# A change to a kernel

A Trainium2 kernel in Tile. Each change is traced through the code before it is run; then its result is given, and at the end why.

## The inputs

From the reference program:

~~~python
D_MODEL = 1024
BATCH = 1
SEQ = 1024
DEPTH = 1
CHUNK = 64
D_MIX = D_MODEL
D_MLSTM = D_MIX // 2
D_POOL = D_MIX - D_MLSTM
N_MLSTM_HEADS = 4
HEAD_DIM = D_MLSTM // N_MLSTM_HEADS
POOL_WINDOWS = (2, 4, 8, 16)
N_POOL_GROUPS = len(POOL_WINDOWS)
POOL_GROUP_DIM = D_POOL // N_POOL_GROUPS
CONV_WIDTH = 4
D_FF = 4 * D_MODEL
OFF_Q = 0
OFF_K = OFF_Q + D_MLSTM
OFF_V = OFF_K + D_MLSTM
OFF_G = OFF_V + D_MLSTM
OFF_O = OFF_G + 2 * N_MLSTM_HEADS
OFF_P = OFF_O + D_MLSTM
D_IN = OFF_P + D_POOL
ALPHA = (2.0 * DEPTH) ** 0.25
BETA = (8.0 * DEPTH) ** -0.25
LN_EPS = 1e-5
_first_inputs = first_inputs
_narrow_inputs = first_inputs
N_META = 16
Q_BLOCK = 128
D_CONV = 512
CONV_WIDTH_2 = 31
N_HEADS = 8
QK_NOPE = 64
QK_ROPE = 32
V_HEAD = 64
D_ATTN = N_HEADS * V_HEAD
Q_LORA = 384
KV_LORA = 256
ROPE_THETA = 10000.0
D_MIX_2 = D_CONV + D_ATTN
D_IN_2 = 2 * D_CONV + Q_LORA + KV_LORA + QK_ROPE
D_FF_2 = 2816
FFN_CONV_WIDTH = 3
EPS = 1e-6
NEG = -1e30
D_MIX_3 = 2 * D_MODEL
def setup_inputs(seed=0):
    out = dict(first_inputs(seed))
    for name, value in second_inputs(seed + 1).items():
        if name != "x":
            out[name + "_2"] = value
    for name, value in third_inputs(seed + 2).items():
        if name != "x":
            out[name + "_3"] = value
    return out
def setup_inputs(seed=0):
    import zlib
    import numpy as np
    out = dict(_drawn_inputs(seed))
    spreads = {}
    factors = {}
    for name, (base, spread) in spreads.items():
        noise = np.random.default_rng([zlib.crc32(name.encode()), seed]).standard_normal(out[name].shape)
        drawn = base * np.exp(spread * noise) if base else spread * noise
        out[name] = __import__('jax').numpy.asarray(drawn.astype(out[name].dtype))
    for name, factor in factors.items():
        out[name] = (out[name] * factor).astype(out[name].dtype)
    return out
~~~

## The kernel

This version passes the check below. Parts that the changes do not touch are left out, as marked.

~~~python
from contextlib import ExitStack
import concourse.bass as bass
import concourse.tile as tile
from concourse import mybir
from concourse._compat import with_exitstack
F32 = mybir.dt.float32
F32R = mybir.dt.float32r
U32 = mybir.dt.uint32
AF = mybir.ActivationFunctionType
ALU = mybir.AluOpType
AX = mybir.AxisListType
PSUM = bass.MemoryType.PSUM
DRAM = bass.MemoryType.DRAM
P = 128
T = 1024
D = 1024
KD = D // P
NT = T // P
ALPHA = 2.0 ** 0.25
NEG = -1e30
PCOLS = {
    "w_conv": (4, 8), "hn_g": (1, 4), "pool_scale": (1, 4), "conv_w_2": (31, 4), "conv_b_2": (1, 4), "q_norm_g_2": (1, 3),
    "kv_norm_g_2": (1, 2), "ffn_conv_w_2": (3, 44), "ffn_conv_b_2": (1, 44), "b_norm_g_3": (1, 8),
}
PC_AT, PC_N = {}, 0
for _n, (_j, _k) in PCOLS.items():
    PC_AT[_n] = PC_N
    PC_N += _j * _k
class Core:
    def __init__(self, ctx, tc, io):
        self.tc, self.nc, self.io = tc, tc.nc, io
        nc = self.nc
        ec = ctx.enter_context
        self.const = ec(tc.tile_pool(name="const", bufs=1))
        self.ring = ec(tc.tile_pool(name="ring", bufs=3))
        self.small = ec(tc.tile_pool(name="small", bufs=8))
        self.mm = ec(tc.tile_pool(name="mm", bufs=5, space=PSUM))
        self.aux = ec(tc.tile_pool(name="aux", bufs=3, space=PSUM))
        self.dram = ec(tc.tile_pool(name="spill", bufs=1, space=DRAM))
        self.ident = self.const.tile([P, P], F32, name="ident")
        nc.sync.dma_start(self.ident, io["c_ident"])
        self.pc = self.const.tile([P, PC_N], F32, name="pc")
        nc.sync.dma_start(self.pc, io["pcols"])
    def pool(self, name, bufs=1, side="left"):
        g = self.tc.tile_pool(name=name, bufs=bufs, side=side, reuse_waits="tile")
        return g, g.__enter__()
    def close(self, g):
        g.__exit__(None, None, None)
    def pmm(self, n=512):
        return self.mm.tile([P, n], F32, tag="mm", name="pmm")
    def paux(self, n=512):
        return self.aux.tile([P, n], F32, tag="aux", name="paux")
    def split(self, hi, lo, src, hi_eng="act"):
        if hi_eng == "act":
            self.nc.scalar.activation(out=hi, in_=src, func=AF.Copy)
        else:
            self.nc.vector.tensor_copy(hi, src)
        self.nc.vector.tensor_tensor(out=lo, in0=src, in1=hi.bitcast(F32), op=ALU.subtract)
    def weight(self, ap, shape, pool=None, tag="w", bufs=None):
        pool = pool or self.ring
        raw = self.ring.tile(shape, F32, tag="raw", name="raw")
        self.nc.sync.dma_start(raw, ap)
        hi = pool.tile(shape, F32R, tag=tag + "hi", name=tag + "hi", bufs=bufs)
        lo = pool.tile(shape, F32R, tag=tag + "lo", name=tag + "lo", bufs=bufs)
        self.split(hi, lo, raw)
        return hi, lo
    def wcols(self, w, c0, n=P, k0=0, kn=KD, **kw):
        ap = w[k0 * P:(k0 + kn) * P, c0:c0 + n].rearrange("(k p) m -> p k m", p=P)
        return self.weight(ap, [P, kn, n], **kw)
    def mm3(self, out, lw, rw, first, last):
        mm = self.nc.tensor.matmul
        mm(out, lw[0], rw[0], start=first, stop=False)
        mm(out, lw[0], rw[1], start=False, stop=False)
        mm(out, lw[1], rw[0], start=False, stop=last)
    def tm4(self, xs, w, c0, cols=((0, P), (P, P), (2 * P, P), (3 * P, P))):
        ps = [self.pmm() for _ in cols]
        nk = len(xs)
        for j in range(nk // 2):
            wt = self.wcols(w, c0, 512, 2 * j, 2)
            for p, (o, n) in zip(ps, cols):
                for k in (2 * j, 2 * j + 1):
                    self.mm3(p[:n], [a[:, o:o + n] for a in xs[k]], [a[:, k % 2, :] for a in wt], k == 0, k == nk - 1)
        return ps
    def rstd(self, var, eps, n=1, scale=1.0):
        nc = self.nc
        rows = var.shape[0]
        v = self.small.tile([P, n], F32, tag=f"rv{n}", name="rv", bufs=6 if n == 1 else 2)[:rows]
        y = self.small.tile([P, n], F32, tag=f"ry{n}", name="ry", bufs=6 if n == 1 else 2)[:rows]
        t = self.small.tile([P, n], F32, tag=f"rt{n}", name="rt", bufs=6 if n == 1 else 2)[:rows]
        r = self.small.tile([P, n], F32, tag=f"rr{n}", name="rr", bufs=6 if n == 1 else 2)[:rows]
        nc.vector.tensor_scalar(out=v, in0=var, scalar1=scale, scalar2=eps, op0=ALU.mult, op1=ALU.add)
        nc.scalar.activation(out=t, in_=v, func=AF.Ln)
        nc.scalar.activation(out=y, in_=t, func=AF.Exp, scale=-0.5)
        if n == 1:
            nc.vector.scalar_tensor_tensor(out=t, in0=y, scalar=v, in1=y, op0=ALU.mult, op1=ALU.mult)
        else:
            nc.vector.tensor_tensor(out=t, in0=y, in1=v, op=ALU.mult)
            nc.vector.tensor_tensor(out=t, in0=t, in1=y, op=ALU.mult)
        nc.vector.tensor_scalar(out=t, in0=t, scalar1=-0.5, scalar2=1.5, op0=ALU.mult, op1=ALU.add)
        nc.vector.tensor_tensor(out=r, in0=y, in1=t, op=ALU.mult)
        return r
    def stats(self, src, n):
        nc = self.nc
        rows = src.shape[0]
        k = (n + 511) // 512
        st = self.small.tile([P, k, 6], F32, tag=f"st{k}", name="st", bufs=4)[:rows]
        mv = self.small.tile([P, 2], F32, tag="mv", name="mv")[:rows]
        for j in range(k):
            nc.vector.bn_stats(out=st[:, j], in_=src[:, j * 512:min(n, j * 512 + 512)])
        nc.vector.bn_aggr(out=mv, in_=st)
        return mv
    def bcast(self, pool, name, n=D, bufs=1):
        t = pool.tile([P, n], F32, tag="bc_" + name, name="bc_" + name, bufs=bufs)
        self.nc.sync.dma_start(t, self.io[name].partition_broadcast(P))
        return t
    def pcol(self, name):
        j, k = PCOLS[name]
        v = self.pc[:, PC_AT[name]:PC_AT[name] + j * k]
        return v.rearrange("p (j k) -> p j k", j=j) if j > 1 else v
    def transposes(self, src, k0, n, rows=P):
        ps = self.aux.tile([P, 4, P], F32, tag="aux", name="ptr")
        for j in range(n):
            self.nc.tensor.transpose(ps[:, j, :], src[:, (k0 + j) * P:(k0 + j + 1) * P], self.ident)
        return ps
def block1(c, x_ap, emit):
    nc, io, tc = c.nc, c.io, c.tc
    H, CH, NCH = 4, 64, 8
    HT = 512
    QS = 128.0 ** -0.5
    spill = [c.dram.tile([P, D], F32, name=f"x1_{t}", tag=f"x1_{t}") for t in range(NT)]
    pools = []
    def pool(*a, **k):
        g, p = c.pool(*a, **k)
        pools.append(g)
        return p
    xp = pool("xp", 9)
    qkp = pool("qkp", 8)
    vp = pool("vp", 4)
    op = pool("op", 2)
    mlp = pool("mlp", 2)
    tp = pool("tp", 11)
    mixp = pool("mixp", 8)
    xrp = pool("xrp", 3)
    cp = pool("cp1", 1)
    mask = cp.tile([P, P], F32, name="mask")
    nc.sync.dma_start(mask, io["c_blk"])
    sel = cp.tile([64, 8, P], F32, name="sel")
    nc.sync.dma_start(sel, io["c_sel"])
    wconv, hng, psc = c.pcol("w_conv"), c.pcol("hn_g"), c.pcol("pool_scale")
    wpool = cp.tile([P, 4, P], F32, name="wpool")
    nc.sync.dma_start(wpool, io["w_pool"].rearrange("g c d -> c g d"))
    pinv = cp.tile([P, 4, 16], F32, name="pinv")
    nc.sync.dma_start(pinv, io["c_pinv"].partition_broadcast(P))
    bg = cp.tile([64, 1], F32, name="bg")
# ... lines 155 to 158 left out
    b1 = c.bcast(cp, "ln1_b")
    nc.vector.tensor_scalar(out=g1, in0=g1, scalar1=ALPHA, scalar2=None, op0=ALU.mult)
    nc.vector.tensor_scalar(out=b1, in0=b1, scalar1=ALPHA, scalar2=None, op0=ALU.mult)
    rows_r = cp.tile([64, HT], F32, name="rows_r")
    rows_c = cp.tile([P, HT], F32, name="rows_c")
    nc.vector.memset(rows_r, 0.0)
    nc.vector.memset(rows_c, 0.0)
    rows_o = cp.tile([64, NCH], F32, name="rows_o")
    nc.vector.memset(rows_o, 0.0)
    mrow = cp.tile([4, 17], F32, name="mrow")
    nc.vector.memset(mrow, 0.0)
    qk_hist = cp.tile([P, 8, 3], F32, name="qk_hist")
    nc.vector.memset(qk_hist, 0.0)
    p_hist = cp.tile([P, 4, 15], F32, name="p_hist")
    nc.vector.memset(p_hist, 0.0)
    state = {}
    zero = cp.tile([P, P + 1], F32, name="zero")
    nc.vector.memset(zero, 0.0)
    def tmp(shape, name):
        return tp.tile(shape, F32, tag="t", name=name)
    def load_x(t):
        xt = xrp.tile([P, D], F32, tag="r", name="xt", bufs=4)
        nc.sync.dma_start(xt, x_ap[t * P:(t + 1) * P, :])
        return xt
    def make_x(hf):
        xs = []
        for kp in range(4):
            xs.append(tuple(xp.tile([P, 2, HT], F32R, tag="x", name="x") for _ in range(2)))
        for tt in range(4):
            xt = load_x(hf * 4 + tt)
            for g in range(2):
                ps = c.transposes(xt, 4 * g, 4)
                for j in range(2):
                    hi, lo = xs[2 * g + j]
                    c.split(hi[:, :, tt * P:(tt + 1) * P], lo[:, :, tt * P:(tt + 1) * P], ps[:, 2 * j:2 * j + 2, :])
        return [tuple(xs[k // 2][s][:, k % 2, :] for s in range(2)) for k in range(KD)]
    def fm(x, c0, n=P, w=None):
        wt = c.wcols(io["w_in"] if w is None else w, c0, n)
        ps = c.pmm()
        for k in range(KD):
            c.mm3(ps[:n], [a[:, k, :] for a in wt], x[k], k == 0, k == KD - 1)
        return ps
    def gates(hf, x):
        ps = fm(x, 0, 64, io["w_gate"])
        def row(nm, bufs=2):
            return tmp([P, NCH, CH], "row" + nm)[0:4]
        def flat(t):
            return t.rearrange("p c l -> p (c l)")
# ... lines 207 to 209 left out
        nc.scalar.activation(out=flat(ab), in_=flat(fr), func=AF.Abs)
        nc.scalar.activation(out=flat(ab), in_=flat(ab), func=AF.Exp, scale=-1.0)
        nc.scalar.activation(out=flat(ab), in_=flat(ab), func=AF.Ln, bias=1.0)
        nc.vector.scalar_tensor_tensor(out=flat(lf), in0=flat(fr), scalar=0.0, in1=flat(ab), op0=ALU.min, op1=ALU.subtract)
        def running(t, opk, nm):
            for s in (1, 2, 4, 8, 16, 32):
                o = row(nm)
                nc.vector.tensor_tensor(out=o[:, :, s:], in0=t[:, :, s:], in1=t[:, :, :CH - s], op=opk)
                nc.vector.tensor_copy(o[:, :, :s], t[:, :, :s])
                t = o
            return t
        a = running(lf, ALU.add, "a")
        b = rows_c[0:4].rearrange("p (c l) -> p c l", c=NCH)
        nc.vector.tensor_tensor(out=b, in0=ir, in1=a, op=ALU.subtract)
        cm = running(b, ALU.max, "b")
        sm = mlp.tile([4, 5, NCH], F32, tag="sm", name="sm")
        gs, ml, gm, so, ge = (sm[:, j, :] for j in range(5))
        nc.vector.tensor_copy(gs, a[:, :, CH - 1])
        nc.vector.tensor_tensor(out=ml, in0=gs, in1=cm[:, :, CH - 1], op=ALU.add)
        o = hf * NCH
        for j in range(NCH):
            nc.vector.scalar_tensor_tensor(
                out=mrow[:, o + j + 1:o + j + 2], in0=gs[:, j:j + 1], scalar=mrow[:, o + j:o + j + 1],
                in1=ml[:, j:j + 1], op0=ALU.add, op1=ALU.max)
        mp, mn = mrow[:, o:o + NCH], mrow[:, o + 1:o + NCH + 1]
        nc.vector.tensor_tensor(out=ge, in0=gs, in1=mn, op=ALU.subtract)
        nc.vector.tensor_tensor(out=so, in0=ge, in1=mp, op=ALU.add)
        nc.scalar.activation(out=rows_o[0:4], in_=so, func=AF.Exp)
        def wide(v):
            return v.unsqueeze(2).to_broadcast([4, NCH, CH])
# ... lines 240 to 242 left out
        nc.vector.tensor_tensor(out=t1, in0=wide(mp), in1=mu, op=ALU.subtract)
        nc.scalar.activation(out=rows_r[32:36], in_=flat(t1), func=AF.Exp)
        nc.vector.tensor_tensor(out=t2, in0=a, in1=mu, op=ALU.add)
        nc.scalar.activation(out=rows_c[64:68], in_=flat(t2), func=AF.Exp, scale=-1.0)
        nc.vector.tensor_tensor(out=t3, in0=b, in1=wide(ge), op=ALU.add)
        nc.scalar.activation(out=rows_c[32:36], in_=flat(t3), func=AF.Exp)
        cols = mlp.tile([P, 4, 3, 4], F32, tag="cols", name="cols")
        pt = c.transposes(rows_c, 0, 4)
        nc.vector.tensor_copy(cols, pt[:, :, 0:96].rearrange("p t (q r) -> p t q r", q=3)[:, :, :, 0:4])
        return cols
    def qk_tile(x, m):
        ps = fm(x, m * P)
# ... lines 255 to 258 left out
        nc.vector.tensor_copy(qk_hist[:, m, :], u[:, HT:HT + 3])
        nc.scalar.activation(out=y, in_=ps, func=AF.Copy, scale=wconv[:, 3, m:m + 1])
        for j in range(3):
            nc.vector.scalar_tensor_tensor(
                out=y, in0=u[:, j:j + HT], scalar=wconv[:, j, m:m + 1], in1=y, op0=ALU.mult, op1=ALU.add)
        r = qkp.tile([P, HT], F32, tag="qk", name="qk")
        nc.scalar.activation(out=r, in_=y, func=AF.Silu)
        return r
    def v_tiles(x):
        vs = [vp.tile([P, H, P + 1], F32, tag="v", name="v") for _ in range(4)]
        for tt, ps in enumerate(c.tm4(x, io["w_in"], 1024)):
            nc.scalar.activation(out=vs[tt][:, :, 0:P], in_=ps.rearrange("p (h d) -> p h d", h=H), func=AF.Copy)
            nc.gpsimd.memset(vs[tt][:, :, P:P + 1], 1.0)
        return vs
    def o_tile(x, h):
        ps = fm(x, 1544 + h * P)
        r = op.tile([P, HT], F32, tag="o", name="o")
        nc.scalar.activation(out=r, in_=ps, func=AF.Sigmoid)
        return r
    def p_tile(hf, x, g):
        ps = fm(x, 2056 + g * P)
# ... lines 280 to 285 left out
        for _ in range(g + 1):
            n = tmp([P, 15 + HT], "ps")
            nc.vector.tensor_tensor(out=n[:, 2 * w - 1:], in0=s[:, 2 * w - 1:], in1=s[:, w - 1:15 + HT - w], op=ALU.add)
            s, w = n, 2 * w
        d = tmp([P, HT], "d")
        nc.vector.scalar_tensor_tensor(out=d, in0=s[:, 15:], scalar=1.0 / win, in1=pd[:, 15:], op0=ALU.mult, op1=ALU.subtract)
        if hf == 0:
            nc.vector.tensor_tensor(out=s[:, 15:31], in0=s[:, 15:31], in1=pinv[:, g, :], op=ALU.mult)
            nc.vector.tensor_tensor(out=d[:, 0:16], in0=s[:, 15:31], in1=pd[:, 15:31], op=ALU.subtract)
        py = c.paux()
        nc.tensor.matmul(py, wpool[:, g, :], d, start=True, stop=True)
        return mix_split(py, psc[:, g:g + 1])
    def mix_split(ps, scale):
        hi = mixp.tile([P, HT], F32R, tag="mhi", name="mhi")
        lo = mixp.tile([P, HT], F32R, tag="mlo", name="mlo")
        nc.scalar.activation(out=hi, in_=ps, func=AF.Copy, scale=scale)
        nc.vector.scalar_tensor_tensor(out=lo, in0=ps, scalar=scale, in1=hi.bitcast(F32), op0=ALU.mult, op1=ALU.subtract)
        return hi, lo
    def head(hf, h, q, k, vs, cols, so):
        mu, si = c.paux(), c.paux()
        nc.tensor.matmul(mu, sel[:, h, :], rows_r, start=True, stop=True)
        pt = tmp([P, 4, P], "pt")
        for t in range(4):
            b = cols[:, t, 0, h:h + 1]
            nc.vector.tensor_scalar(out=pt[:, t, :], in0=mu[:, t * P:(t + 1) * P], scalar1=b, scalar2=b, op0=ALU.max, op1=ALU.subtract)
        nc.scalar.activation(out=pt, in_=pt, func=AF.Exp, scale=-1.0)
        nc.vector.scalar_tensor_tensor(
            out=pt, in0=pt, scalar=QS, in1=mask.unsqueeze(1).to_broadcast([P, 4, P]), op0=ALU.mult, op1=ALU.mult)
        sc = c.paux()
        for t in range(4):
            nc.tensor.matmul(sc[:, t * P:(t + 1) * P], k[:, t * P:(t + 1) * P], q[:, t * P:(t + 1) * P], start=True, stop=True)
# ... lines 317 to 323 left out
        for t in range(4):
            nc.vector.tensor_scalar(out=ks[:, t, :], in0=kt[:, t, :], scalar1=cols[:, t, 1, h:h + 1], scalar2=None, op0=ALU.mult)
        hn = tmp([P, 4, P + 1], "hn")
        st = mlp.tile([P, 4, 6], F32, tag="hst", name="hst")
        mv = mlp.tile([P, 4, 2], F32, tag="hmv", name="hmv")
        for t in range(4):
            num = c.paux(P + 1)
            pairs = []
            for e in range(2):
# ... lines 333 to 335 left out
                if hf == 1 and j == NCH - 1:
                    continue
                ds = c.paux(P + 1)
                nc.tensor.matmul(ds, ks[e * CH:(e + 1) * CH, t, :], vs[t][e * CH:(e + 1) * CH, h, :], start=True, stop=True)
                s_out = mlp.tile([P, P + 1], F32, tag=f"state{h}", name="state", bufs=3)
                if s_in is zero:
                    nc.vector.tensor_copy(s_out, ds)
                else:
                    nc.vector.scalar_tensor_tensor(out=s_out, in0=s_in, scalar=so[:, h, j:j + 1], in1=ds, op0=ALU.mult, op1=ALU.add)
                state[h] = s_out
            nc.tensor.matmul(num, w[:, t, :], vs[t][:, h, :], start=True, stop=False)
# ... lines 347 to 352 left out
        sm = mlp.tile([P, 4, 4], F32, tag="hsm", name="hsm")
        dd, rr, r2, sc4 = (sm[:, j, :] for j in range(4))
        nc.vector.scalar_tensor_tensor(out=dd, in0=hn[:, :, P], scalar=-1.0, in1=hn[:, :, P], op0=ALU.mult, op1=ALU.max)
        nc.vector.tensor_tensor(out=dd, in0=dd, in1=cols[:, :, 2, h], op=ALU.max)
        nc.vector.reciprocal(out=rr, in_=dd)
        nc.vector.tensor_tensor(out=r2, in0=rr, in1=rr, op=ALU.mult)
        nc.vector.tensor_tensor(out=r2, in0=r2, in1=mv[:, :, 1], op=ALU.mult)
        rs = c.rstd(r2, 1e-5, 4)
        nc.vector.tensor_tensor(out=sc4, in0=rr, in1=rs, op=ALU.mult)
        for t in range(4):
            nc.vector.tensor_scalar(
                out=hn[:, t, 0:P], in0=hn[:, t, 0:P], scalar1=mv[:, t, 0:1], scalar2=sc4[:, t:t + 1], op0=ALU.subtract, op1=ALU.mult)
        ps = c.aux.tile([P, 4, P], F32, tag="aux", name="ptr")
        for t in range(4):
            nc.tensor.transpose(ps[:, t, :], hn[:, t, 0:P], c.ident)
        y = tmp([P, HT], "yh")
        nc.vector.tensor_scalar(out=y, in0=ps.rearrange("p t l -> p (t l)"), scalar1=hng[:, h:h + 1], scalar2=None, op0=ALU.mult)
        return y
    def gate_mix(y, o):
        nc.vector.tensor_tensor(out=y, in0=y, in1=o, op=ALU.mult)
        hi = mixp.tile([P, HT], F32R, tag="mhi", name="mhi")
        lo = mixp.tile([P, HT], F32R, tag="mlo", name="mlo")
        c.split(hi, lo, y)
        return hi, lo
    def chunk_decays():
        ps = c.paux()
        for h in range(H):
            nc.tensor.matmul(ps[:, h * NCH:(h + 1) * NCH], sel[:, h, :], rows_o, start=True, stop=True)
        so = mlp.tile([P, H, NCH], F32, tag="so", name="so")
        nc.vector.tensor_copy(so, ps[:, 0:H * NCH].rearrange("p (h n) -> p h n", h=H))
        return so
    def w_out(hf, mix):
        r = []
        for half in range(2):
            for tt, ps in enumerate(c.tm4(mix, io["w_out"], half * 512)):
                if half == 0:
                    r.append(xrp.tile([P, D], F32, tag="r", name="r", bufs=4))
                    nc.sync.dma_start(r[tt], x_ap[(hf * 4 + tt) * P:(hf * 4 + tt + 1) * P, :])
                v = r[tt][:, half * 512:half * 512 + 512]
                nc.vector.scalar_tensor_tensor(out=v, in0=v, scalar=ALPHA, in1=ps, op0=ALU.mult, op1=ALU.add)
                if half == 1:
                    layer_norm(c, r[tt], g1, b1, 1e-5)
                    nc.sync.dma_start(spill[hf * 4 + tt], r[tt])
    mixes = []
    for hf in range(2):
        x = make_x(hf)
        cols = gates(hf, x)
        so = chunk_decays()
        qk = [qk_tile(x, m) for m in (0, 4, 1, 5, 2, 6, 3, 7)]
# ... lines 402 to 405 left out
        for g in range(H):
            o = o_tile(x, g)
            y_p.append(p_tile(hf, x, g))
            y_m.append(gate_mix(head(hf, g, qk[2 * g], qk[2 * g + 1], vs, cols, so), o))
        mixes.append(y_m + y_p)
    w_out(1, mixes[1])
# ... lines 412 to 414 left out
def layer_norm(c, r, g, b, eps):
    nc = c.nc
    mv = c.stats(r, D)
    rs = c.rstd(mv[:, 1:2], eps)
    nc.vector.scalar_tensor_tensor(out=r, in0=r, scalar=mv[:, 0:1], in1=g, op0=ALU.subtract, op1=ALU.mult)
    nc.vector.scalar_tensor_tensor(out=r, in0=r, scalar=rs, in1=b, op0=ALU.mult, op1=ALU.add)
def ff1(c, spill, emit):
    nc, io = c.nc, c.io
# ... lines 423 to 430 left out
    acc = [accp.tile([P, D], F32, tag=f"acc{t}", name=f"acc{t}") for t in range(NT)]
    xt = [[tuple(xtp.tile([P, 4, 512], F32R, tag=f"x{hf}{g}{s}", name="x1t") for s in range(2)) for g in range(2)] for hf in range(2)]
    for t in range(NT):
        nc.sync.dma_start(acc[t], spill[t])
        hf, tt = divmod(t, 4)
        for g in range(2):
            ps = c.transposes(acc[t], 4 * g, 4)
            hi, lo = (a[:, :, tt * P:(tt + 1) * P] for a in xt[hf][g])
            nc.scalar.activation(out=hi, in_=ps, func=AF.Copy, scale=1.0 / ALPHA)
            nc.vector.scalar_tensor_tensor(
                out=lo, in0=ps, scalar=1.0 / ALPHA, in1=hi.bitcast(F32), op0=ALU.mult, op1=ALU.subtract)
    NG = 16
    GK = 2
    def up(g):
        hs = []
        for i in range(GK):
            wt = c.wcols(io["w_ff1"], (g * GK + i) * P)
            hi = hp.tile([P, T], F32R, tag=f"hhi{i}", name="hhi")
            lo = hp.tile([P, T], F32R, tag=f"hlo{i}", name="hlo")
            for hf in range(2):
                ps = c.pmm()
                for k in range(KD):
                    c.mm3(ps, [a[:, k, :] for a in wt], [a[:, k % 4, :] for a in xt[hf][k // 4]], k == 0, k == KD - 1)
                r = tp.tile([P, 512], F32, tag="r", name="r")
# ... lines 455 to 460 left out
    def down(g, hs):
        ws = [c.wcols(io["w_ff2"], 0, D, g * GK + i, 1, pool=wp, tag="w2") for i in range(GK)]
        for t in range(NT):
            for half in range(2):
                ps = c.pmm()
                s = slice(half * 512, half * 512 + 512)
                for i in range(GK):
                    c.mm3(ps, [a[:, t * P:(t + 1) * P] for a in hs[i]], [a[:, 0, s] for a in ws[i]], i == 0, i == GK - 1)
                nc.vector.tensor_tensor(out=acc[t][:, s], in0=acc[t][:, s], in1=ps, op=ALU.add)
    hs = up(0)
    for g in range(NG):
        nxt = up(g + 1) if g + 1 < NG else None
        down(g, hs)
        hs = nxt
    c.close(gx)
    def room(nm):
        return hp.tile([P, D], F32, tag={"g": "hlo0", "m": "hhi0", "n": "hhi1"}[nm], name=nm)
    emit(None, None, room)
    for t in range(NT):
        layer_norm(c, acc[t], g2, b2, 1e-5)
# ... lines 481 to 483 left out
NM = 16
L = T + NM
GROUPS = ((0, 348), (348, 346), (694, 346))
EPS = 1e-6
class Block2:
    def __init__(self, c):
        self.c = c
    def start(self, room):
        c = self.c
        nc, io = c.nc, c.io
        self.ghn, hn = c.pool("hn", 1)
        self.hn = tuple(hn.tile([P, KD, L], F32R, tag=f"hn{s}", name="hn") for s in range(2))
        self.res = [c.dram.tile([P, D], F32, name=f"x2_{t}", tag=f"x2_{t}") for t in range(NT)]
        self.g = room("g")
        nc.sync.dma_start(self.g, io["mix_norm_g_2"].partition_broadcast(P))
        m = room("m")
        nc.vector.memset(m, 0.0)
        nc.sync.dma_start(m[0:NM], io["meta_tokens_2"])
        self.norm(m, NM, 0, room)
    def take(self, t, tile_, room):
        if t is None:
            return self.start(room)
        self.c.nc.sync.dma_start(self.res[t], tile_)
        self.norm(tile_, P, NM + t * P, room)
    def norm(self, src, rows, c0, room):
        c = self.c
        n = room("n")
        to_fm(c, rms(c, src, n, self.g), self.hn, c0, rows)
def rms(c, src, n, g, d=D):
    nc = c.nc
    ss = c.small.tile([P, 1], F32, tag="ss", name="ss")
    nc.scalar.activation(out=n, in_=src, func=AF.Square, accum_out=ss)
    rs = c.rstd(ss, EPS, scale=1.0 / d)
    nc.vector.scalar_tensor_tensor(out=n, in0=src, scalar=rs, in1=g, op0=ALU.mult, op1=ALU.mult)
    return n
def to_fm(c, src, dst, c0, rows=P, k0=0, nk=KD):
    for g in range(nk // 4):
        ps = c.transposes(src, 4 * g, 4)
        k = k0 + 4 * g
        hi, lo = (a[:, k:k + 4, c0:c0 + rows] for a in dst)
        c.split(hi, lo, ps[:, :, 0:rows])
def block2(b2, emit):
    c = b2.c
    nc, io, tc = c.nc, c.io, c.tc
    NH = 8
    SC = 96.0 ** -0.5
    mm = nc.tensor.matmul
    hn = b2.hn
    gc, cp = c.pool("c2", 1, side="right")
    tab = cp.tile([P, L], F32, name="tab")
    nc.sync.dma_start(tab, io["c_rope"])
    ones = cp.tile([P, P], F32, name="ones")
    nc.vector.memset(ones, 1.0)
    rep = cp.tile([P, P], F32, name="rep")
    nc.sync.dma_start(rep, io["c_rep"])
    bd = cp.tile([P, NH, 64], F32, name="bd")
# ... lines 540 to 545 left out
    qscale = cp.tile([P, NT + 1], F32, name="qscale")
# ... lines 547 to 550 left out
    TILES = [(0, NM)] + [(NM + i * P, P) for i in range(NT)]
    def fm(w, c0, k, x, evac):
        wt = c.wcols(w, c0, P, 0, k)
        for o, n in GROUPS:
            ps = c.pmm()
            for i in range(k):
                c.mm3(ps[:, :n], [a[:, i, :] for a in wt], [a[:, i, o:o + n] for a in x], i == 0, i == k - 1)
            evac(o, n, ps[:, :n])
    def temp():
        return tp.tile([P, 348], F32, tag="t", name="t")
    us = []
    for j in range(4):
        sg = {}
        def ev_gate(o, n, ps):
            sg[o] = temp()[:, :n]
            nc.scalar.activation(out=sg[o], in_=ps, func=AF.Sigmoid)
        u = up.tile([P, 30 + L], F32, tag="ua", name="u")
        nc.gpsimd.memset(u[:, 0:30], 0.0)
        def ev_a(o, n, ps):
            nc.vector.tensor_tensor(out=u[:, 30 + o:30 + o + n], in0=ps, in1=sg[o], op=ALU.mult)
# ... lines 571 to 574 left out
    def taps():
        for j in range(4):
            acc = up.tile([P, L], F32, tag="ua", name="cacc")
            nc.vector.tensor_scalar(
                out=acc, in0=us[j][:, 0:L], scalar1=cw[:, 0, j:j + 1], scalar2=cb[:, j:j + 1], op0=ALU.mult, op1=ALU.add)
            yield
            for i in range(1, 31):
                nc.vector.scalar_tensor_tensor(
                    out=acc, in0=us[j][:, i:i + L], scalar=cw[:, i, j:j + 1], in1=acc, op0=ALU.mult, op1=ALU.add)
                yield
            accs.append(acc)
    bg = taps()
    def pull(n):
        for _ in range(n):
            if next(bg, 1) == 1:
                return
    ckv = [ckp.tile([P, L], F32, tag="s", name="ckv", bufs=2) for _ in range(2)]
    sums = [c.paux() for _ in GROUPS]
    for j in range(2):
        def ev(o, n, ps):
            nc.scalar.activation(out=ckv[j][:, o:o + n], in_=ps, func=AF.Copy)
            sq = temp()[:, :n]
            nc.scalar.activation(out=sq, in_=ps, func=AF.Square)
            i = [g[0] for g in GROUPS].index(o)
            mm(sums[i][:, :n], ones, sq, start=j == 0, stop=j == 1)
        fm(io["w_in_2"], 1408 + j * P, KD, hn, ev)
        pull(8)
    ckh = ckp.tile([P, 2, L], F32R, name="ckh")
    ckl = ckp.tile([P, 2, L], F32R, name="ckl")
    for (o, n), ps in zip(GROUPS, sums):
        v, y, t = (temp()[:, :n] for _ in range(3))
        nc.vector.tensor_scalar(out=v, in0=ps[:, :n], scalar1=1.0 / 256, scalar2=EPS, op0=ALU.mult, op1=ALU.add)
        nc.scalar.activation(out=t, in_=v, func=AF.Ln)
        nc.scalar.activation(out=y, in_=t, func=AF.Exp, scale=-0.5)
        nc.vector.tensor_tensor(out=t, in0=y, in1=v, op=ALU.mult)
        nc.vector.tensor_tensor(out=t, in0=t, in1=y, op=ALU.mult)
        nc.vector.tensor_scalar(out=t, in0=t, scalar1=-0.5, scalar2=1.5, op0=ALU.mult, op1=ALU.add)
        nc.vector.tensor_tensor(out=v, in0=y, in1=t, op=ALU.mult)
        for j in range(2):
# ... lines 614 to 616 left out
    krt = ckp.tile([P, L], F32, name="krt")
    def ev_kr(o, n, ps):
        nc.vector.tensor_tensor(out=krt[64:128, o:o + n], in0=ps[64:128], in1=tab[64:128, o:o + n], op=ALU.mult)
        krs = temp()[64:96, :n]
        nc.scalar.activation(out=krs, in_=krt[96:128, o:o + n], func=AF.Copy)
        nc.vector.tensor_tensor(out=krt[64:96, o:o + n], in0=krt[64:96, o:o + n], in1=krs, op=ALU.add)
    fm(io["w_kr"], 0, KD, hn, ev_kr)
    pull(8)
    cqh = cqp.tile([P, 3, L], F32R, name="cqh")
    cql = cqp.tile([P, 3, L], F32R, name="cql")
    ssq = c.paux()
    for j in range(3):
        sq = ckp.tile([P, L], F32, tag="s", name="sq", bufs=2)
        def ev(o, n, ps):
            g = qg[:, j:j + 1]
            nc.scalar.activation(out=cqh[:, j, o:o + n], in_=ps, func=AF.Copy, scale=g)
            nc.vector.scalar_tensor_tensor(
                out=cql[:, j, o:o + n], in0=ps, scalar=g, in1=cqh[:, j, o:o + n].bitcast(F32), op0=ALU.mult, op1=ALU.subtract)
            nc.scalar.activation(out=sq[:, o:o + n], in_=ps, func=AF.Square)
        fm(io["w_in_2"], 1024 + j * P, KD, hn, ev)
        for i, (o, n) in enumerate(TILES):
            mm(ssq[:, 2 * i:2 * i + 2], sq[:, o:o + P], ones[:, 0:2], start=j == 0 and i == 0, stop=j == 2 and i == NT)
        pull(8)
    nc.vector.memset(qscale, 1.0)
    sv = c.small.tile([P, NT + 1], F32, tag="sv", name="sv", bufs=1)
# ... lines 642 to 644 left out
    rq = c.rstd(sv, EPS, NT + 1, 1.0 / 384)
    nc.vector.tensor_scalar(out=qscale, in0=rq, scalar1=SC, scalar2=None, op0=ALU.mult)
    c.close(b2.ghn)
    gkk, kp = c.pool("kf", 1)
    kf = [kp.tile([P, L], F32, name=f"kf{h}") for h in range(NH)]
    vt = [kp.tile([P, 512], F32, name=f"vt{i}") for i in range(NT)]
    vm = kp.tile([P, 512], F32, name="vm")
    vbd = kp.tile([P, NH, 64], F32, name="vbd")
# ... lines 653 to 657 left out
        def ev(o, n, ps):
            nc.scalar.activation(out=kf[2 * j][0:64, o:o + n], in_=ps[0:64], func=AF.Copy)
            nc.scalar.activation(out=kf[2 * j + 1][0:64, o:o + n], in_=ps[64:128], func=AF.Copy)
# ... lines 661 to 663 left out
    for i, (o, n) in enumerate(TILES):
        ps = c.pmm()
        for k in range(2):
            c.mm3(ps[:n], [a[:, k, o:o + n] for a in ckv_hl], [a[:, k, :] for a in wv], k == 0, k == 1)
        if i == 0:
            nc.vector.memset(vm, 0.0)
            nc.scalar.activation(out=vm[:NM], in_=ps[:NM], func=AF.Copy)
        else:
            nc.scalar.activation(out=vt[i - 1], in_=ps, func=AF.Copy)
    ps = c.paux()
    mm(ps, rep, vm, start=True, stop=True)
    nc.vector.tensor_tensor(out=vbd, in0=ps.rearrange("p (h d) -> p h d", h=NH), in1=bd, op=ALU.mult)
    c.close(gk)
    gqf, qp = c.pool("qf", 1)
    qf = [qp.tile([P, L], F32, name=f"qf{h}") for h in range(NH)]
    for h in range(NH):
        def ev(o, n, ps):
            nc.vector.tensor_tensor(out=qf[h][:, o:o + n], in0=ps, in1=tab[:, o:o + n], op=ALU.mult)
# ... lines 682 to 688 left out
    mix_d = [c.dram.tile([P, D], F32, name=f"mix_{t}", tag=f"mix_{t}") for t in range(NT + 1)]
    def conv_norm(i):
        o, n = TILES[i]
        ps = c.paux()
        for j in range(4):
            nc.tensor.transpose(ps[:n, j * P:(j + 1) * P], accs[j][:, o:o + n], c.ident)
        y = op.tile([P, 512], F32, name=f"ctok{i}")
        mv = c.stats(ps[:n], 512)
        rs = c.rstd(mv[:, 1:2], EPS)
        nc.vector.scalar_tensor_tensor(out=y[:n], in0=ps[:n], scalar=mv[:, 0:1], in1=lng[:n], op0=ALU.subtract, op1=ALU.mult)
        nc.vector.scalar_tensor_tensor(out=y[:n], in0=y[:n], scalar=rs, in1=lnb[:n], op0=ALU.mult, op1=ALU.add)
        ctok.append(y)
    def conv_out(i):
        o, n = TILES[i]
        y = ctok[i]
        t = c.ring.tile([P, 512], F32, tag="wlo", name="t")
        ss = c.small.tile([P, 1], F32, tag="ss", name="ss")
        nc.scalar.activation(out=t[:n], in_=y[:n], func=AF.Square, accum_out=ss[:n])
        rs = c.rstd(ss[:n], EPS, scale=1.0 / 512)
        nc.vector.scalar_tensor_tensor(out=y[:n], in0=y[:n], scalar=rs, in1=cog[:n], op0=ALU.mult, op1=ALU.mult)
        nc.sync.dma_start(mix_d[i][:n, 0:512], y[:n])
    def attention(i):
        o, n = TILES[i]
        nk = i * P
        qs = qscale[:n, i:i + 1]
        sm = c.paux(P)
        for h in range(NH):
            mm(sm[:n, h * NM:(h + 1) * NM], qf[h][:, o:o + n], kf[h][:, 0:NM], start=True, stop=True)
        smv = sm[:n].rearrange("p (h k) -> p h k", h=NH)
        mx = sp.tile([P, NH, 3], F32, tag="mx", name="mx")[:n]
        nmx = sp.tile([P, 2, NH], F32, tag="nmx", name="nmx")[:n]
        den = sp.tile([P, NH, 3], F32, tag="den", name="den")[:n]
        nc.vector.memset(den, 0.0)
        nc.vector.tensor_reduce(out=mx[:, :, 0], in_=smv, axis=AX.X, op=ALU.max)
        ops = c.paux()
        nb = (nk + 511) // 512
        for h in range(NH):
            banks = []
            for b in range(nb):
                w = min(512, nk - b * 512)
                ps = c.pmm()
                mm(ps[:, :w], qf[h][:, o:o + n], kf[h][:, NM + b * 512:NM + b * 512 + w], start=True, stop=True)
                if b == nb - 1:
                    nc.vector.memset(ps[0:64, w - 64:w], NEG)
# ... lines 733 to 736 left out
            for b, (ps, w) in enumerate(banks):
                p = c.ring.tile([P, 512], F32, tag="raw", name="p")
                nc.scalar.activation(
                    out=p[:, :w], in_=ps[:, :w], func=AF.Exp, scale=qs, bias=nmx[:, 1, h:h + 1], accum_out=den[:, h, b + 1:b + 2])
                pt = c.pmm()
                for j in range(w // P):
                    nc.tensor.transpose(pt[:, j * P:(j + 1) * P], p[:, j * P:(j + 1) * P], c.ident)
                pts = c.ring.tile([P, 512], F32, tag="whi", name="pts")
                if (h + b) % 2:
                    nc.scalar.activation(out=pts[:, :w], in_=pt[:, :w], func=AF.Copy)
                else:
                    nc.vector.tensor_copy(pts[:, :w], pt[:, :w])
                for j in range(w // P):
                    mm(ops[:, h * 64:(h + 1) * 64], pts[:, j * P:(j + 1) * P], vt[b * 4 + j][:, h * 64:(h + 1) * 64],
                       start=h == 0 and b == 0 and j == 0, stop=False)
        pm = sp.tile([P, P], F32, tag="pm", name="pm")
# ... lines 753 to 757 left out
        nc.vector.tensor_tensor(out=pmv, in0=smv, in1=nmx[:, 0, :].unsqueeze(2).to_broadcast([n, NH, NM]), op=ALU.subtract)
        nc.scalar.activation(out=pm[:n], in_=pm[:n], func=AF.Exp, scale=qs)
        nc.vector.tensor_reduce(out=den[:, :, 0], in_=pmv, axis=AX.X, op=ALU.add)
        pt = c.paux(P)
        nc.tensor.transpose(pt, pm, c.ident)
        pms = sp.tile([P, P], F32, tag="pms", name="pms")
        nc.vector.tensor_copy(pms, pt)
        mm(ops[:n], pms[:, :n], vbd.rearrange("p h d -> p (h d)"), start=nb == 0, stop=True)
        rd = sp.tile([P, NH], F32, tag="rd", name="rd")[:n]
        nc.vector.tensor_reduce(out=rd, in_=den, axis=AX.X, op=ALU.add)
        nc.vector.reciprocal(out=rd, in_=rd)
        y = sp.tile([P, 512], F32, tag="y", name="y")
        t = c.ring.tile([P, 512], F32, tag="wlo", name="t")
# ... lines 771 to 773 left out
        ss = c.small.tile([P, 1], F32, tag="ss", name="ss")
        nc.scalar.activation(out=t[:n], in_=y[:n], func=AF.Square, accum_out=ss[:n])
        rs = c.rstd(ss[:n], EPS, scale=1.0 / 512)
        nc.vector.scalar_tensor_tensor(out=y[:n], in0=y[:n], scalar=rs, in1=aog[:n], op0=ALU.mult, op1=ALU.mult)
        nc.sync.dma_start(mix_d[i][:n, 512:D], y[:n])
# ... lines 779 to 790 left out
    LF = T + 2
    gn, np_ = c.pool("n2", 1)
    n2 = tuple(np_.tile([P, KD, LF], F32R, tag=f"n2{s}", name="n2") for s in range(2))
# ... lines 794 to 796 left out
    spill = [c.dram.tile([P, D], F32, name=f"h2_{t}", tag=f"h2_{t}") for t in range(NT)]
    mix = [mp.tile([P, KD, NM + 4 * P], F32R, tag=f"m{s}", name="mix") for s in range(2)]
    for half in range(2):
        lo_t = 0 if half == 0 else 5
        tiles = TILES[lo_t:lo_t + (5 if half == 0 else 4)]
        base = tiles[0][0]
        for j, (o, n) in enumerate(tiles):
            z = rp.tile([P, D], F32, tag="n", name="z", bufs=2)
# ... lines 805 to 807 left out
            to_fm(c, z, mix, o - base, n)
        cols = [(o - base, n) for o, n in tiles]
        r = []
        for ch in range(2):
            xs = [tuple(a[:, k, :] for a in mix) for k in range(KD)]
            for j, ps in enumerate(c.tm4(xs, io["w_out_2"], ch * 512, cols)):
                n = tiles[j][1]
                if ch == 0:
                    r.append(rp.tile([P, D], F32, tag="r", name="r", bufs=5))
                    nc.sync.dma_start(r[j][:n], io["meta_tokens_2"] if lo_t + j == 0 else b2.res[lo_t + j - 1])
                v = r[j][:n, ch * 512:ch * 512 + 512]
                nc.vector.tensor_tensor(out=v, in0=v, in1=ps[:n], op=ALU.add)
                if ch == 1:
                    t = lo_t + j - 1
                    nt = rp.tile([P, D], F32, tag="n", name="n", bufs=2)
# ... lines 823 to 835 left out
def rms_rows(c, src, n, g, rows, d=D):
    nc = c.nc
    ss = c.small.tile([P, 1], F32, tag="ss", name="ss")
    nc.scalar.activation(out=n[:rows], in_=src[:rows], func=AF.Square, accum_out=ss[:rows])
    rs = c.rstd(ss[:rows], EPS, scale=1.0 / d)
    nc.vector.scalar_tensor_tensor(out=n[:rows], in0=src[:rows], scalar=rs, in1=g[:rows], op0=ALU.mult, op1=ALU.mult)
def ffn2(c, n2, gn, spill, emit):
    nc, io = c.nc, c.io
    NF = 22
    LF = T + 2
    FG = ((0, 342), (342, 342), (684, 342))
# ... lines 847 to 850 left out
    acc = [accp.tile([P, D], F32, tag=f"acc{t}", name=f"acc{t}") for t in range(NT)]
# ... lines 852 to 854 left out
    def half(m):
        wt = c.wcols(io["w_ffn_up_2"], m * P)
        x = tp.tile([P, LF], F32, tag="x", name="x")
        y = tp.tile([P, T], F32, tag="y", name="y")
# ... lines 859 to 868 left out
    def up(m):
        g = half(m)
        nc.scalar.activation(out=g, in_=g, func=AF.Silu)
        v = half(NF + m)
        nc.vector.tensor_tensor(out=v, in0=v, in1=g, op=ALU.mult)
        hi = hp.tile([P, T], F32R, tag="hhi", name="hhi")
        lo = hp.tile([P, T], F32R, tag="hlo", name="hlo")
        c.split(hi, lo, v)
        return hi, lo
    def down(m, h):
        w = c.wcols(io["w_ffn_down_2"], 0, D, m, 1, pool=wp, tag="w2")
        for t in range(NT):
            for half_ in range(2):
                ps = c.pmm()
                s = slice(half_ * 512, half_ * 512 + 512)
                c.mm3(ps, [a[:, t * P:(t + 1) * P] for a in h], [a[:, 0, s] for a in w], True, True)
                nc.vector.tensor_tensor(out=acc[t][:, s], in0=acc[t][:, s], in1=ps, op=ALU.add)
# ... lines 886 to 891 left out
    def room(nm):
        return tp.tile([P, D], F32, tag="x", name="n") if nm == "n" else hp.tile([P, D], F32, tag="hlo", name=nm)
    fg = hp.tile([P, D], F32, tag="hhi", name="fg")
    nc.sync.dma_start(fg, io["final_norm_g_2"].partition_broadcast(P))
    emit(None, None, room)
    for t in range(NT):
        n = tp.tile([P, D], F32, tag="y", name="xf")
# ... lines 899 to 902 left out
class Block3:
    def __init__(self, c):
        self.c = c
    def take(self, t, tile_, room):
        c = self.c
        nc = c.nc
        if t is None:
            self.gh, hp = c.pool("h3", 1)
            self.h = tuple(hp.tile([P, KD, T], F32R, tag=f"h3{s}", name="h3") for s in range(2))
            self.res = [c.dram.tile([P, D], F32, name=f"x3_{t}", tag=f"x3_{t}") for t in range(NT)]
            self.g = room("g")
            nc.sync.dma_start(self.g, c.io["pre_norm_g_3"].partition_broadcast(P))
            return
        nc.sync.dma_start(self.res[t], tile_)
        to_fm(c, rms(c, tile_, room("n"), self.g), self.h, t * P)
def block3(b3, out):
    c = b3.c
    nc, io = c.nc, c.io
    mm = nc.tensor.matmul
    hT = b3.h
    W = io["w_in_3"]
    G, NH, HT = 8, 4, 512
    KM = 16
    QS = 128.0 ** -0.5
    gc, cp = c.pool("c3", 1, side="right")
    tri = cp.tile([P, P], F32, name="tri")
    nc.sync.dma_start(tri, io["c_tri"])
    blk = cp.tile([P, P], U32, name="blk")
    nc.sync.dma_start(blk, io["c_blk"].bitcast(U32))
    ws = cp.tile([P, G, P], F32, name="ws")
# ... lines 933 to 935 left out
    bs = cp.tile([P, G, P], F32, name="bs")
    nc.sync.dma_start(bs, io["a_b_s_3"].partition_broadcast(P))
    bng = c.pcol("b_norm_g_3")
    vn_d = [c.dram.tile([P, D], F32, name=f"vn{t}", tag=f"vn{t}") for t in range(NT)]
    la_d = [c.dram.tile([P, 512], F32, name=f"la{t}", tag=f"la{t}") for t in range(NT)]
    mix_d = [[c.dram.tile([P, HT], F32, name=f"mx{k}_{hf}", tag=f"mx{k}_{hf}") for hf in range(2)] for k in range(KM)]
    def fm(c0, n, evac, w=W):
        wt = c.wcols(w, c0, n)
        for hf in range(2):
            ps = c.pmm()
            s = slice(hf * HT, hf * HT + HT)
            for k in range(KD):
                c.mm3(ps[:n], [a[:, k, :] for a in wt], [a[:, k, s] for a in hT], k == 0, k == KD - 1)
            evac(hf, s, ps[:n])
    gt, tp = c.pool("v3", 2, side="right")
    wa2 = tp.tile([P, 512], F32, name="wa2", bufs=1)
# ... lines 952 to 954 left out
    blr = tp.tile([P, T], F32, tag="blr", name="blr", bufs=1)
    nc.gpsimd.memset(blr, 0.0)
    nc.gpsimd.memset(blr[32:33], 1.0)
    def ev_lr(hf, s, ps):
        nc.scalar.activation(out=blr[0:16, s], in_=ps, func=AF.Copy)
    fm(6144, 16, ev_lr)
    for t in range(NT):
        ps = c.paux()
        mm(ps, blr[:, t * P:(t + 1) * P], wa2, start=True, stop=True)
        e = tp.tile([P, 512], F32, tag="e", name="e")
# ... lines 965 to 970 left out
    for th in range(2):
        v = [tp.tile([P, D], F32, tag="v", name="v", bufs=5) for _ in range(4)]
# ... lines 973 to 983 left out
    scz = [vp.tile([P, 4, P], F32, name=f"scz{i}") for i in range(2)]
    for z in scz:
        nc.gpsimd.memset(z, 0.0)
    zero = vp.tile([P, 256], F32, name="zero")
    nc.gpsimd.memset(zero, 0.0)
    def sgu(g):
        u = tp.tile([P, T], F32, tag="u", name="u")
        sg = tp.tile([P, T], F32, tag="sg", name="sg", bufs=1)
        vn = tp.tile([P, NT, P], F32, tag="vn", name="vn", bufs=1)
        for t in range(NT):
            nc.sync.dma_start(vn[:, t, :], vn_d[t][:, g * P:(g + 1) * P])
        def ev_u(hf, s, ps):
            nc.scalar.activation(out=u[:, s], in_=ps, func=AF.Gelu)
        def ev_g(hf, s, ps):
            nc.scalar.activation(out=sg[:, s], in_=ps, func=AF.Silu)
        fm(g * P, P, ev_u)
        fm(2048 + g * P, P, ev_g)
        for hf in range(2):
# ... lines 1002 to 1005 left out
            e = tp.tile([P, 4, P], F32, tag="e", name="e", bufs=1)
# ... lines 1007 to 1011 left out
    def tmp(nm):
        return sp.tile([P, HT], F32, tag="t", name=nm)
    def ch3(t):
        return t.rearrange("p (c l) -> p c l", l=64)
    def products(h):
        q, k, v, sg = {}, {}, [], {}
        def ev_q(hf, s, ps):
            q[hf] = vp.tile([P, HT], F32, tag="q", name="q", bufs=3)
            nc.scalar.activation(out=q[hf], in_=ps, func=AF.Copy, scale=QS)
        def ev_k(hf, s, ps):
            k[hf] = vp.tile([P, HT], F32, tag="k", name="k", bufs=3)
            nc.scalar.activation(out=k[hf], in_=ps, func=AF.Copy)
# ... lines 1024 to 1026 left out
        for t in range(NT):
# ... lines 1028 to 1030 left out
            v.append(vp.tile([P, 256], F32, tag="v", name="v", bufs=10))
            nc.scalar.activation(out=v[t], in_=ps[:, 0:256], func=AF.Copy)
        for j in range(2):
            def ev_sg(hf, s, ps):
                sg[hf, j] = vp.tile([P, HT], F32, tag="sg", name="sg", bufs=4)
                nc.scalar.activation(out=sg[hf, j], in_=ps, func=AF.Silu)
            fm(5120 + h * 256 + j * P, P, ev_sg)
        return q, k, v, sg
    def gla(h, q, k, v, sg):
        la = vp.tile([P, NT, P], F32, tag="la", name="la", bufs=1)
# ... lines 1041 to 1043 left out
        for hf in range(2):
# ... lines 1045 to 1047 left out
            ends = vp.tile([P, 3, 8], F32, tag="ends", name="ends", bufs=2)
# ... lines 1049 to 1051 left out
            def wide(i):
                return ends[:, i, :].unsqueeze(2).to_broadcast([P, 8, 64])
# ... lines 1054 to 1074 left out
            ss = vp.tile([P, 4], F32, tag="ss", name="ss", bufs=2)
            os = []
            for t in range(4):
                vv = v[hf * 4 + t]
                pairs = []
                for e in range(2):
# ... lines 1081 to 1085 left out
                    s2 = vp.tile([P, 256], F32, tag="state", name="state", bufs=4)
# ... lines 1087 to 1097 left out
                ov = vp.tile([P, 256], F32, tag="ov", name="ov", bufs=5)
# ... lines 1099 to 1104 left out
            for j in range(2):
                pt = c.aux.tile([P, 4, P], F32, tag="aux", name="ptr")
# ... lines 1107 to 1123 left out
    for hf in range(2):
        xs = []
        for k2 in range(KM // 2):
            hi = mp.tile([P, 2, HT], F32R, tag=f"hi{k2}", name="hi")
            lo = mp.tile([P, 2, HT], F32R, tag=f"lo{k2}", name="lo")
            raw = c.ring.tile([P, 2, HT], F32, tag="raw", name="mraw")
# ... lines 1130 to 1133 left out
        y = [yp.tile([P, D], F32, tag="y", name="y", bufs=5) for _ in range(4)]
        for ch in range(2):
            for tt, ps in enumerate(c.tm4(xs, io["w_out_3"], ch * 512)):
                nc.scalar.activation(out=y[tt][:, ch * 512:ch * 512 + 512], in_=ps, func=AF.Copy)
                if ch:
                    t = hf * 4 + tt
                    xr = yp.tile([P, D], F32, tag="xr", name="xr", bufs=2)
                    nc.sync.dma_start(xr, b3.res[t])
                    n = yp.tile([P, D], F32, tag="n", name="n", bufs=1)
# ... lines 1143 to 1148 left out
def kernel_body(ctx: ExitStack, tc: tile.TileContext, io: dict, out: bass.AP, only=None):
    c = Core(ctx, tc, io)
    nc = c.nc
    def store(t, a, room):
        if t is not None:
            nc.sync.dma_start(out[t * P:(t + 1) * P, :], a)
    def feed(take):
        g, hp = c.pool("hpx", 2, side="right")
        def room(nm):
            return hp.tile([P, D], F32, tag=nm, name=nm)
        take(None, None, room)
        for t in range(NT):
            a = hp.tile([P, D], F32, tag="a", name="a")
            nc.sync.dma_start(a, io["x"][t * P:(t + 1) * P, :])
            take(t, a, room)
        c.close(g)
# ... lines 1165 to 1233 left out
def kernel(**inputs):
# ... lines 1235 to 1239 left out
    for name, a in lay_out(inputs).items():
        arrays[f"in_{name}_dram"] = a
        io[name] = nc.dram_tensor(f"in_{name}_dram", a.shape, mybir.dt.from_np(a.dtype), kind="ExternalInput").ap()
    out = nc.dram_tensor("out_0_dram", (T, D), F32, kind="ExternalOutput").ap()
# ... lines 1244 to 1248 left out
~~~

## The check

Each version is built for the chip and then run in the instruction-level simulator with its race detector on. The run must end, and the outputs must be finite and agree with the reference within bounds. A version can fail by a data race, a semaphore race, a deadlock, NaN or inf, wrong values, a read of memory that it has not written, or a refusal by the build. The simulator fills memory that was never written with NaN and refuses most reads of bytes that still belong to an earlier tile. Tile gives a tile its slot at its first write; tiles of one tag take their slots in the order in which the code first writes them, while other ready work may be reordered; a deadlock over slots is found when the kernel is built. The race detector takes semaphore waits and drains, with what follows from them, as order. Queue order serves between TensorE's matmuls and transposes, except in the row-tile case below; on another engine it does not order a compute instruction's write after an earlier compute instruction's read, whatever the distance. It also counts as data races, when nothing orders them, two engines on one PSUM bank and 32-partition quadrant, reads included; two matmuls from different row tiles of one tiling mode into one bank and quadrant; and two Pool instructions in which different Q7 cores both read or both write the same 16 partitions, the cores being counted from each operand's start partition. A wait on an engine's compute instruction covers its earlier compute instructions. Most reads of SBUF or PSUM bytes last written under another tensor's name are refused, padding included.

## Change 1, to the kernel above

~~~diff
--- before.py
+++ after.py
@@ -6,6 +6,7 @@
 F32 = mybir.dt.float32
 F32R = mybir.dt.float32r
 U32 = mybir.dt.uint32
+I32 = mybir.dt.int32
 AF = mybir.ActivationFunctionType
 ALU = mybir.AluOpType
 AX = mybir.AxisListType
@@ -34,8 +35,8 @@
         self.const = ec(tc.tile_pool(name="const", bufs=1))
         self.ring = ec(tc.tile_pool(name="ring", bufs=3))
         self.small = ec(tc.tile_pool(name="small", bufs=8))
-        self.mm = ec(tc.tile_pool(name="mm", bufs=5, space=PSUM))
-        self.aux = ec(tc.tile_pool(name="aux", bufs=3, space=PSUM))
+        self.mm = ec(tc.tile_pool(name="mm", bufs=4, space=PSUM))
+        self.aux = ec(tc.tile_pool(name="aux", bufs=4, space=PSUM))
         self.dram = ec(tc.tile_pool(name="spill", bufs=1, space=DRAM))
         self.ident = self.const.tile([P, P], F32, name="ident")
         nc.sync.dma_start(self.ident, io["c_ident"])
@@ -84,21 +85,19 @@
     def rstd(self, var, eps, n=1, scale=1.0):
         nc = self.nc
         rows = var.shape[0]
-        v = self.small.tile([P, n], F32, tag=f"rv{n}", name="rv", bufs=6 if n == 1 else 2)[:rows]
-        y = self.small.tile([P, n], F32, tag=f"ry{n}", name="ry", bufs=6 if n == 1 else 2)[:rows]
-        t = self.small.tile([P, n], F32, tag=f"rt{n}", name="rt", bufs=6 if n == 1 else 2)[:rows]
-        r = self.small.tile([P, n], F32, tag=f"rr{n}", name="rr", bufs=6 if n == 1 else 2)[:rows]
+        v, h, t, y = (self.small.tile([P, n], F32, tag=f"r{i}{n}", name=f"r{i}", bufs=4 if n == 1 else 2)[:rows] for i in "vhty")
         nc.vector.tensor_scalar(out=v, in0=var, scalar1=scale, scalar2=eps, op0=ALU.mult, op1=ALU.add)
-        nc.scalar.activation(out=t, in_=v, func=AF.Ln)
-        nc.scalar.activation(out=y, in_=t, func=AF.Exp, scale=-0.5)
-        if n == 1:
-            nc.vector.scalar_tensor_tensor(out=t, in0=y, scalar=v, in1=y, op0=ALU.mult, op1=ALU.mult)
-        else:
-            nc.vector.tensor_tensor(out=t, in0=y, in1=v, op=ALU.mult)
-            nc.vector.tensor_tensor(out=t, in0=t, in1=y, op=ALU.mult)
-        nc.vector.tensor_scalar(out=t, in0=t, scalar1=-0.5, scalar2=1.5, op0=ALU.mult, op1=ALU.add)
-        nc.vector.tensor_tensor(out=r, in0=y, in1=t, op=ALU.mult)
-        return r
+        nc.vector.tensor_scalar(
+            out=y.bitcast(I32), in0=v.bitcast(I32), scalar1=-0.5, scalar2=float(0x5F3759DF), op0=ALU.mult, op1=ALU.add)
+        nc.vector.tensor_scalar(out=h, in0=v, scalar1=-0.5, scalar2=None, op0=ALU.mult)
+        for _ in range(3):
+            if n == 1:
+                nc.vector.scalar_tensor_tensor(out=t, in0=y, scalar=h, in1=y, op0=ALU.mult, op1=ALU.mult)
+            else:
+                nc.vector.tensor_tensor(out=t, in0=y, in1=y, op=ALU.mult)
+                nc.vector.tensor_tensor(out=t, in0=t, in1=h, op=ALU.mult)
+            nc.vector.scalar_tensor_tensor(out=y, in0=t, scalar=1.5, in1=y, op0=ALU.add, op1=ALU.mult)
+        return y
     def stats(self, src, n):
         nc = self.nc
         rows = src.shape[0]
~~~

### Trace

1. The diff, in order.
   - A name `I32` is added.
   - `self.mm` goes from 5 to 4 PSUM slots and `self.aux` from 3 to 4. This touches tags "mm" and "aux", one bank per slot.
   - `rstd` allocates `v, h, t, y` under tags `rv/rh/rt/ry` plus `n`, with 4 slots at n == 1 (was 6) and 2 otherwise. Tag `rr` goes and `rh` arrives.
   - Ln and Exp on ScalarE, with one Newton step, are replaced by an int32 seed and three Newton steps on VectorE. `y` is returned in place of `r`.

2. PSUM space. `pmm` gives [P, 512] F32 = 2048 bytes, one bank. 4 + 4 = 8 banks, where it was 5 + 3 = 8. All 8 banks exist, so space is fine.

3. SBUF space in `small`. At n == 1 there were 4 tags × 6 slots and now there are 4 × 4. At n = 4 and n = 9 there are still 4 tags × 2 slots. The pool does not grow.

4. Seed arithmetic: does an integer operand with a fractional scalar give the right bits? VectorE computes in fp32 and converts integer operands. For v = 1.0 the bits are 0x3F800000 = 1065353216. Times -0.5 is -532676608, plus 1597463007 gives 1064786399, rounded to fp32 at that magnitude (spacing 64). As bits this is just under 1.0, near 0.966. A seed error of tens of units in the last place is negligible. `float(0x5F3759DF)` is itself rounded to a multiple of 128, which is harmless too.

5. Newton: `h = -0.5 v`, `t = (y*h)*y = -0.5 v y²`, `y = (t + 1.5) * y`. For v = 1, y = 0.966: t = -0.4666, y = 0.966 × 1.0334 = 0.9983. The second trip gives about 0.999996 and the third reaches fp32 rounding. The `n != 1` branch forms y², then times h, the same value. The values close. A zero variance leaves v = eps, positive in every printed call.

6. Who writes the bytes read? `v` is written by the first `tensor_scalar` over `[:rows]`. `y` is written through `bitcast(I32)` on the same tile over the same rows, then read as F32. `h` is written before the loop, and `t` before its read on each trip. The scalar `h` is [rows, 1] F32, a legal pointer scalar. All operands are in SBUF. In-place `y` uses matching element addresses. Tile orders the same-engine read-after-writes by its access tracking. Nothing is exposed here.

7. Slots of `y`. In `layer_norm`, `rs` is consumed by the next VectorE instruction. In `rms`, `rms_rows`, `conv_norm` and `conv_out` it is likewise consumed at once. Four slots rotate without two long-lived holders. `rq` with n = 9 is read straight after into `qscale`. In `head`, n = 4 feeds `sc4` at once.

8. Now the mm pool at 4 slots: who holds several mm tiles at a time?
   - Ordinary `fm` loops hold one each.
   - `down` holds one per (t, half).
   - Attention has `nk = i * P`, at most 1024, so `nb = 2`: two score banks plus one `pt` makes 3. The lines between 732 and 737 are left out, but the printed holders fit.
   - `tm4` with its default `cols` holds 4: `ps = [self.pmm() for _ in cols]`. In block 1 and block 3 that is exactly 4 slots. The next call's p0 needs the previous p0 released by its evacuation, which depends on nothing later. This is satisfiable.

9. `tm4` in block 2. `tiles = TILES[lo_t:lo_t + (5 if half == 0 else 4)]` with `lo_t = 0` gives (0,16), (16,128), (144,128), (272,128), (400,128): five entries. `cols = [(o - base, n) for o, n in tiles]` has five entries, and the call is `c.tm4(xs, io["w_out_2"], ch * 512, cols)`. So `ps` has five mm tiles: p0 to p4. The pool has four slots. `n = 16` for p0 does not shrink its padding, since a PSUM tile is padded to a bank.

10. Could p4 wait harmlessly for p0? `nk = len(xs) = 8`, so `for j in range(nk // 2)` runs j = 0..3.
    - At j = 0 the code writes p0, p1, p2, p3, filling slots 0 to 3, then first-writes p4. That needs one of those four to be released.
    - A release follows every accessor of the tile. p0 is written at j = 0, 1, 2, 3, with `k == nk - 1` true only at k = 7, and is then read by `nc.vector.tensor_tensor(out=v, in0=v, in1=ps[:n], ...)` after `tm4` returns. p1, p2 and p3 have the same life.

11. Can the scheduler bring p0's j = 1..3 matmuls ahead of p4's first? Tile may reorder ready work, so take the most generous case.
    - p0 at j = 3 needs the fourth weight pair. `wcols` with no pool uses `self.ring`, tags "whi" and "wlo", 3 slots each because `bufs=None` falls to the pool's 3.
    - Pairs w0, w1, w2 take the three slots. w3's `hi` needs w0's slot.
    - w0 is read by `for p, (o, n) in zip(ps, cols)` for all five, p4 included. Its release waits for p4's j = 0 matmuls.
    - Cycle: p4's first write → release of one of p0..p3 → its j = 3 matmul → w3 in slot 0 → release of w0 → p4's j = 0 matmul. No order of the remaining work breaks it.

12. Was this met before the change? With 5 slots, p4 took slot 4 directly, so the cycle did not exist. The passing code therefore depended on 5 for this call. The later half with four tiles would fit.

13. The aux pool grew, so its users only gain: `sums` holds 3, and `ssq` comes after they are consumed.

14. Weighing. The arithmetic of `rstd` and the PSUM total close. Left-out lines (attention, gates and others) do not bear on `tm4` or on the printed call in block 2. The slot cycle in step 11 is certain on every schedule and is found when the kernel is built, before anything is simulated. An unseen builder objection to the fractional int32 scalar is the only rival, and the printed lines do not support one. The forecast is a deadlock over the mm slots in the first `w_out_2` `tm4` call with five columns.

Verdict before the run: it deadlocks (chance of passing: 3 in 100).

### Result

The version deadlocked.

~~~text
DeadlockException: Deadlock detected!
Tile whi_13644 (needed by I-13646, InstActivation from kernel.py::56) is waiting for a slot of tag 'whi' (without tag= or offset=, a tile's tag is its name) of pool 'ring' (bufs=3); all of that tag's slots are held by whi_13536, whi_13572, whi_13608.
Tile raw_13770 (needed by I-13771, InstDMACopy from kernel.py::63) is waiting for a slot of tag 'raw' (without tag= or offset=, a tile's tag is its name) of pool 'ring' (bufs=3); all of that tag's slots are held by raw_13642, raw_13698, raw_13734.
Tile r_14195 (needed by I-14196, InstDMACopy from kernel.py::816) is waiting for a slot of tag 'r' (without tag= or offset=, a tile's tag is its name) of pool 'r2' (bufs=5); all of that tag's slots are held by r_13678, r_13681, r_13684, r_13687, r_13690.
Tile pmm_13533 (needed by I-13564, InstMatmult from kernel.py::73) is waiting for a slot of tag 'mm' of pool 'mm' (bufs=4); all of that tag's slots are held by pmm_13529, pmm_13530, pmm_13531, pmm_13532.
If the tiles on a line above must be live at the same time, raise bufs= for their tag or give some of them another tag.
  line 1243, in kernel: with tile.TileContext(nc) as tc:
~~~

## Trying a fix

Steps 9 to 11 found this. pmm_13533 is p4, waiting on p0 to p3, pmm_13529 to pmm_13532; whi_13644 is w3, waiting on w0 to w2. The repair must supply a fifth bank; one of the four aux slots can, keeping the 4 and 4 split.

~~~diff
--- before.py
+++ after.py
@@ -75,5 +75,5 @@
         mm(out, lw[1], rw[0], start=False, stop=last)
     def tm4(self, xs, w, c0, cols=((0, P), (P, P), (2 * P, P), (3 * P, P))):
-        ps = [self.pmm() for _ in cols]
+        ps = [self.pmm() if i < 4 else self.paux() for i in range(len(cols))]
         nk = len(xs)
         for j in range(nk // 2):
~~~

The fifth accumulator takes an aux bank of the same shape, so w0 can be released and w3 loaded. Calls with four columns are unchanged and PSUM stays at eight banks. While p4 is held, three aux slots remain for transposes. The remaining risk is a hidden fault: the int32 seed has not yet been simulated, and a later block might hold a slot cycle in left-out lines. Chance of passing: 88 in 100.

The patched version passed the check.

The run confirms that one aux bank breaks the cycle and that the integer seed agrees with the reference within bounds in the simulator; the patched version was not run on a chip. The patch cures the fault and keeps the whole change. It gives up one of the four aux slots, which transposes could use, while a call with five columns holds it. No other printed `tm4` call passes more than four. A fifth bank was not the only repair, though the try says that the repair must supply one: splitting the five columns over two `tm4` calls would also keep each call within four mm slots, at the price of loading the weights twice.

## Why change 1 failed

The rule that decides the case comes from the stated check: a tile takes its slot at its first write, and a cycle of tiles waiting for slots is a deadlock found when the kernel is built. The message shows that a slot stays held while its tile still has accesses to come. Before the change, `bufs=5` for `mm` gave the five-column call one bank for each accumulator, so the weight ring could turn over.

On a chip. The build stops while the instructions are being ordered, so no program exists and nothing reaches a chip.

The trace in hindsight. Steps 9 to 11 decided it, and they hold. Step 7 is false in one detail: in `layer_norm` and `conv_norm` the next VectorE instruction after `rstd` uses `mv[:, 0:1]`, and `rs` is read only by the one after it. This changes nothing about the slots. Recounted: the seed for 1.0 is 1064786399 before rounding, about 0.966 as a float; the PSUM total is 8 banks before and after. The first result does not test the integer seed's values, since the build stopped; the patched version keeps that seed and agreed with the reference within bounds. Step 8's attention count rests partly on left-out lines.

To carry over. When a PSUM pool loses a slot, find the call that holds the most accumulators of its tag open at once, including calls that pass a longer column list than the default, and check whether the weight ring is too short to finish the early accumulators first.
